# A change to a kernel

A Trainium2 kernel in Tile for eight cores. Each change is traced through the code before it is run; then its result is given, and at the end why.

## The inputs

From the reference program:

~~~python
D_MODEL = 1024
BATCH = 1
SEQ = 256
DEPTH = 2
CHUNK = 64
HEAD_DIM = 64
EPS = 1e-6
ATTN_HEADS = 8
ATTN_WIDTH = ATTN_HEADS * HEAD_DIM
LEFT_CHUNKS = 8
BAND_CHUNKS = LEFT_CHUNKS + 1
BAND_LEN = BAND_CHUNKS * CHUNK
MAX_REL = 128
REL_TABLE = MAX_REL + CHUNK
SSM_WIDTH = D_MODEL // 4
SSM_GROUP = 16
SSM_GROUPS = SSM_WIDTH // SSM_GROUP
SSM_STATE = 64
DT_MIN = 1e-3
DT_MAX = 1e-1
RET_HEADS = 4
RET_WIDTH = RET_HEADS * HEAD_DIM
ROPE_BASE = 10000.0
MIX_WIDTH = ATTN_WIDTH + SSM_WIDTH + RET_WIDTH
IN_WIDTH = 3 * ATTN_WIDTH + SSM_WIDTH + 4 * RET_WIDTH
N_GROUPS = 4
EXPERTS_PER_GROUP = 8
N_EXPERTS = N_GROUPS * EXPERTS_PER_GROUP
TOP_K = 2
EXPERT_FF = 256
kernel_name = "hybrid_streaming_encoder_hmoe"
~~~

The reference program's inputs, by name, type and shape, before any split over the cores:

~~~text
x: bfloat16 [1, 256, 1024]
c: bfloat16 [1, 1024]
norm1_g: bfloat16 [2, 1024]
norm2_g: bfloat16 [2, 1024]
w_ada: bfloat16 [2, 1024, 6144]
b_ada: bfloat16 [2, 6144]
w_in: bfloat16 [2, 1024, 2816]
attn_rel_bias: bfloat16 [2, 8, 192]
ssm_a_re: bfloat16 [2, 16, 64]
ssm_a_im: bfloat16 [2, 16, 64]
ssm_log_dt: bfloat16 [2, 16]
ssm_b_re: bfloat16 [2, 16, 64, 16]
ssm_b_im: bfloat16 [2, 16, 64, 16]
ssm_c_re: bfloat16 [2, 16, 16, 64]
ssm_c_im: bfloat16 [2, 16, 16, 64]
ssm_d: bfloat16 [2, 256]
ssm_w_glu: bfloat16 [2, 256, 256]
ssm_b_glu: bfloat16 [2, 256]
ret_gn_g: bfloat16 [2, 256]
w_out: bfloat16 [2, 1024, 1024]
moe_w_group: bfloat16 [2, 1024, 4]
moe_b_group: bfloat16 [2, 4]
moe_w_expert: bfloat16 [2, 1024, 32]
moe_b_expert: bfloat16 [2, 32]
moe_w_gate: bfloat16 [2, 32, 1024, 256]
moe_w_up: bfloat16 [2, 32, 1024, 256]
moe_w_down: bfloat16 [2, 32, 256, 1024]
final_g: bfloat16 [1024]
~~~

## The kernel

This version passes the check below. Parts that the changes do not touch are left out, as marked.

~~~python
import math
import numpy as np
import ml_dtypes
import concourse.bass as bass
from concourse import mybir
BF = mybir.dt.bfloat16
F32 = mybir.dt.float32
I32 = mybir.dt.int32
E = mybir.EngineType
A = mybir.ActivationFunctionType
O = mybir.AluOpType
X = mybir.AxisListType.X
RG = [list(range(8))]
CORES = ("core_a", "core_b", "hbm")
EPS = 1e-6
MAGIC = 12582912.0
C1 = 6.28125
C2 = 2.0 * math.pi - C1
TWO_PI = 6.2831845
CAP = 64
def input_shard_spec():
    return {
# ... lines 23 to 51 left out
    lg = np.log1p(-np.exp2(-5.0 - np.arange(4)))
# ... lines 53 to 60 left out
def kernel(tc, ins, outs):
# ... lines 62 to 66 left out
    scr = nc.dram_tensor("rb_scratch", [2, 512], BF)
    pid = nc.sync.partition_id()
    V, S, G, PE, SP = nc.vector, nc.scalar, nc.gpsimd, nc.tensor, nc.sync
    sync = mybir.DependencyInfo(mybir.DependencyClass.Sync, mybir.DependencyReason.DATA)
    def tt(o, a, b, op, e=None):
        return (e or V).tensor_tensor(out=o, in0=a, in1=b, op=op)
    def ts(o, a, s1, op0, s2=None, op1=None, e=None):
        kw = {} if op1 is None else dict(op1=op1)
        return (e or V).tensor_scalar(out=o, in0=a, scalar1=s1, scalar2=s2, op0=op0, **kw)
    def stt(o, a, s, b, op0, op1):
        return V.scalar_tensor_tensor(out=o, in0=a, scalar=s, in1=b, op0=op0, op1=op1)
    with (
# ... lines 79 to 82 left out
    ):
        def ps(dt=F32, name="ps"):
            return pm.tile([128, 512 if dt == F32 else 1024], dt, name=name, tag="ps")
        modp = [kp.tile([128, 8, n], F32, name=f"modp{i}") for i, n in enumerate((16, 32, 16, 32))]
        yts = [kp.tile([128, 2, 32], BF, name=f"yts{l}") for l in range(2)]
        h2k = [[kp.tile([128, 2, 512], BF, name=f"h2k{l}{j}") for j in range(2)] for l in range(2)]
        msk = [kp.tile([128, 2, 4], BF, name=f"msk{l}") for l in range(2)]
        cwk = [kp.tile([128, 2, 4], BF, name=f"cwk{l}") for l in range(2)]
        mrv = [[kp.tile([128, 8, 64], BF, name=f"mrv{l}{j}") for j in range(4)] for l in range(2)]
        prv = [[kp.tile([128, 8, 64], BF, name=f"prv{l}{j}") for j in range(4)] for l in range(2)]
        hT1 = [[kp.tile([128, 4, 256], BF, name=f"hT1_{l}{j}") for j in range(2)] for l in range(2)]
        fin = [kp.tile([128, 2, 256], BF, name=f"fin{j}") for j in range(4)]
        wrt = kp.tile([128, 8, 2, 36], BF, name="wrt")
        shared = [wrt[:]] + [t[:] for t in modp + yts + sum(prv, []) + sum(h2k, []) + msk + cwk + sum(mrv, []) + hT1[0] + hT1[1] + fin]
        with tc.collective(replica_groups=RG, shared_outs=shared, sems=len(shared)) as cc:
            nsem = [0]
            def xchg(dst, src, **kw):
                sem = cc.sems[nsem[0]]
                nsem[0] += 1
                inc = cc.remote_dma_broadcast_einops(dst, src, remote_sem=sem, **kw)
                cc.wait_inc(sem, inc, acquire=[dst])
            paced = []
            WINDOW = 6
            def pload(o, i):
                d = SP.dma_start(out=o, in_=i)
                if len(paced) >= WINDOW:
                    tc.add_manual_dep(d.ins, paced[-WINDOW].ins.name, sync, reason="pace")
                paced.append(d)
                return d
            ccol = kp.tile([128, 1], BF, name="ccol")
            SP.dma_start(out=ccol[:], in_=ins["c"][:, :].rearrange("o p -> p o"))
            wada = kp.tile([128, 6144], BF, name="wada", tag="wada")
            SP.dma_start(out=wada[:, 0:2048], in_=ins["w_ada"][0, :, 0:2048])
            xown = kp.tile([32, 1024], BF, name="xown")
            cst = kp.tile([128, 768], BF, name="cst")
            SP.dma_start(out=cst[:, 0:256], in_=cst_d[:, 0:256])
            SP.dma_start(out=xown[:], in_=ins["x"][0, bass.ds(pid * 32, 32), :])
            rb = kp.tile([2, 192], BF, name="rb")
            bgl = kp.tile([1, 2, 256], BF, name="bgl")
            are = kp.tile([128, 2], BF, name="are")
            aim = kp.tile([128, 2], BF, name="aim")
            ldt = kp.tile([128, 2], BF, name="ldt")
# ... lines 125 to 129 left out
            dmy = kp.tile([128, 4], F32, name="dmy")
            epst = kp.tile([128, 1], F32, name="epst")
            V.memset(dmy[:], 0.0)
            econ = kp.tile([128, 2], F32, name="econ")
            G.memset(econ[:], math.e)
            V.memset(epst[:], EPS)
            nhalf = kp.tile([128, 2], F32, name="nhalf")
            V.memset(nhalf[:], -0.5)
            onesrow = kp.tile([1, 32], BF, name="onesrow")
            V.memset(onesrow[:], 1.0)
            bbs = [kp.tile([128, 2, 128], BF, name=f"bb{l}") for l in range(2)]
            for l in range(2):
                V.memset(bbs[l][:], 0.0)
            cb = kp.tile([32, 2, 2, 128], BF, name="cb")
# ... lines 144 to 146 left out
            perm = kp.tile([128, 128], BF, name="perm")[:]
            anti = kp.tile([128, 128], BF, name="anti")[:]
            masked = kp.tile([1, 128], BF, name="masked")
            V.memset(masked[:], 0.0)
            V.memset(masked[:, 0:64], -30000.0)
            row64 = kp.tile([1, 64], BF, name="row64")
            V.memset(row64[:], 1.0)
            trow = kp.tile([128, 256], BF, name="trow")[:]
            slot = kp.tile([128, 4 * CAP], BF, name="slot")[:]
            full = kp.tile([128, 128], BF, name="full")[:]
            tri = kp.tile([128, 128], BF, name="tri")[:]
            G.iota(trow, pattern=[[1, 256]], base=0, channel_multiplier=0, allow_small_or_imprecise_dtypes=True)
            win = [kp.tile([128, 8, 448], BF, name="win", tag="win")]
# ... lines 160 to 176 left out
            rowsA = kp.tile([96, 128], BF, name="rowsA")
            SP.dma_start(out=rowsA[:], in_=ins["b_ada"][:, :].rearrange("l (j p) -> (l j) p", p=128))
            rowsB = kp.tile([40, 128], BF, name="rowsB")
# ... lines 180 to 183 left out
            rbx = kp.tile([2, 512], BF, name="rbx")
            hk = [kp.tile([128, 384], BF, name=f"hk{l}") for l in range(2)]
            br = kp.tile([128, 2, 2, 16], BF, name="br")
            dd = kp.tile([32, 2], BF, name="dd")
            dec = kp.tile([128, 384], BF, name="dec")
            wrs = kp.tile([128, 2, 36], BF, name="wrs")
            gng = kp.tile([128, 2, 32], BF, name="gng")
            gnh = kp.tile([128, 2, 32], F32, name="gnh")
            mod = kp.tile([128, 96], F32, name="mod")
            bada = kp.tile([128, 96], F32, name="bada")
            gvec = kp.tile([128, 40], F32, name="gvec")
            scal = kp.tile([128, 4, 8], F32, name="scal")
            cond = kp.tile([128, 1], BF, name="cond")
            small = lambda nm: kp.tile([128, 2], F32, name=nm)
            mark = {}
            fills = []
            def fill():
                if fills:
                    next(fills[0], None)
            def mod_send(i, w, c0, n, split=None, e=None):
                p = ps(name="pmod")
                def mm(a, b):
                    for j in range(a, b):
                        PE.matmul(p[:, j:j + 1], lhsT=w[:, (c0 % 48 + j) * 128:(c0 % 48 + j + 1) * 128],
                                  rhs=cond[:], start=True, stop=True)
                mm(0, split or n)
                m = kp.tile([128, n], F32, name=f"mods{i}")
                def go():
                    if split:
                        mm(split, n)
                    last = S.copy(out=m[:], in_=p[:, 0:n]) if e is S else V.tensor_copy(m[:], p[:, 0:n])
                    xchg(modp[i][:], m[:], repeat="R p f -> S p R f")
                    return last
                return go
            def mod_recv(i, c0, n):
                V.tensor_reduce(out=mod[:, c0:c0 + n], in_=modp[i][:].rearrange("p r j -> p j r"), axis=X, op=O.add)
                fill()
                tt(mod[:, c0:c0 + n], mod[:, c0:c0 + n], bada[:, c0:c0 + n], O.add)
                fill()
            def make_scale(l, which):
                sc = mod[:, l * 48 + which * 24 + 8: l * 48 + which * 24 + 16]
                stt(scal[:, l * 2 + which, :], sc, 1.0, gvec[:, which * 16 + l * 8: which * 16 + l * 8 + 8], O.add, O.mult)
                fill()
                return scal[:, l * 2 + which, :], mod[:, l * 48 + which * 24: l * 48 + which * 24 + 8]
            def warm(n):
                pw = ps(name="pw")
                for i in range(n):
                    PE.matmul(pw[:, 0:256], lhsT=ident, rhs=cst[:, 0:256], start=(i == 0), stop=(i == n - 1))
            def norm(xT, scale_shift, outs_bf, nwarm=0, r_first=False, reload=A.Exp, pre=None):
                sq = wk.tile([128, 8, 32], BF, name="nsq")
# ... lines 234 to 242 left out
                m = wk.tile([128, 32], F32, name="nms")
                S.activation(out=m[:], in_=p[:, 0:32], func=A.Sqrt, bias=epst[:])
                xs = wk.tile([128, 8, 32], F32, name="nxs")
                r = wk.tile([128, 32], F32, name="nrs")
# ... lines 247 to 264 left out
                xr = [wk.tile([128, 4, 32], F32, name=f"nxr{j}") for j in range(2)]
# ... lines 266 to 276 left out
            def send_h1(l, xT, reload=A.Exp, pre=None):
                def ss():
                    if l == 0:
                        mod_recv(0, 0, 16)
                    else:
                        return sc1
                    return make_scale(l, 0)
                h1b = [kp.tile([128, 4, 32], BF, name=f"h1b{l}{j}") for j in range(2)]
                last = norm(xT, ss, [t[:] for t in h1b], nwarm=(24 if l == 0 else 10), r_first=(l == 0), reload=reload, pre=pre)
                for j in range(2):
                    xchg(hT1[l][j][:], h1b[j][:], repeat="R p k t -> S p k (R t)")
                return last
            cosT, ssA, ssB = [], [], []
            def ssm_tables(l, inter=iter(())):
                for _ in ssm_tables2(l, inter):
                    pass
                return tabfin[0]
            tabfin = []
            def ssm_tables2(l, inter=iter(())):
                c2 = kp.tile([128, 512], BF, name=f"cosT{l}")
                s2 = kp.tile([128, 512], BF, name=f"sinA{l}")
                s3 = kp.tile([128, 512], BF, name=f"sinB{l}")
                jobs = [(c2[:, 0:256], 0.25), (s2[:, 0:256], 0.0)]
                fs = [wk.tile([128, 256], F32, name=f"scf256{i}", tag=f"scf256{i}") for i in range(2)]
                ks = [wk.tile([128, 256], F32, name=f"sck256{i}", tag=f"sck256{i}") for i in range(2)]
# ... lines 302 to 315 left out
                def fin():
                    G.tensor_copy(c2[:, 256:512], c2[:, 0:256])
                    ts(s2[:, 256:512], s2[:, 0:256], -1.0, O.mult, e=G)
                    G.tensor_copy(s3[:, 0:256], s2[:, 0:256])
                    G.tensor_copy(s3[:, 256:512], s2[:, 0:256])
                tabfin.append(fin)
            def ssm_weights(l):
                bb = bbs[l]
                t1 = wk.tile([128, 2, 16], F32, name="bt1")
                t2 = wk.tile([128, 2, 16], F32, name="bt2")
                ts(t1[:], br[:, l], wr[:, l:l + 1], O.mult)
                ts(t2[:], br[:, l], wi[:, l:l + 1], O.mult)
                for g in range(2):
                    q = slice(g * 64, (g + 1) * 64)
                    o = bb[q].rearrange("p j (c f) -> p j c f", c=4)[:, :, :, g * 16:(g + 1) * 16]
                    four = lambda x: x.unsqueeze(1).to_broadcast([64, 4, 16])
                    tt(o[:, 0], four(t1[q, 0, :]), four(t2[q, 1, :]), O.subtract)
                    tt(o[:, 1], four(t1[q, 1, :]), four(t2[q, 0, :]), O.add)
            def ssm_weights_t(l):
                bb = bbs[l]
                p = ps(BF)
                bT = kp.tile([128, 256], BF, name=f"bT{l}")
# ... lines 338 to 341 left out
                cT = kp.tile([128, 3, 32], BF, name=f"cT{l}")
# ... lines 343 to 348 left out
            def ssm_skip(l):
                p = ps()
                PE.matmul(p[:, 0:32], lhsT=rep4[:], rhs=dgo[l][:], start=True, stop=True)
                dg = kp.tile([128, 32], BF, name=f"dg{l}")
                return dg, lambda: V.tensor_copy(dg[:], p[:, 0:32])
            def attn_bias(l):
                p = ps()
                PE.matmul(p[:, 0:256], lhsT=anti, rhs=hk[l][:, 128:384], start=True, stop=False)
                PE.matmul(p[:, 256:512], lhsT=anti, rhs=hk[l][:, 0:256], start=False, stop=False)
                for c in (64, 448):
                    PE.matmul(p[:, c:c + 64], lhsT=masked[:], rhs=row64[:], start=False, stop=(c == 448))
                b = kp.tile([128, 512], BF, name=f"bias{l}")
                if l == 0:
                    S.copy(out=b[:], in_=p[:])
                else:
                    V.tensor_copy(b[:], p[:])
                return b
            S.activation(out=dmy[0:1, 0:1], in_=dmy[0:1, 1:2], func=A.Tanh)
            th = kp.tile([128, 1], F32, name="cth")
            S.activation(out=th[:], in_=ccol[:], func=A.Tanh, scale=0.5)
            cf = kp.tile([128, 1], F32, name="cf")
# ... lines 370 to 381 left out
            def behind(x):
                def ld(o, i):
                    d = SP.dma_start(out=o, in_=i)
                    tc.add_manual_dep(d.ins, x.ins.name, sync, reason="behind the exchange")
                return ld
            load_win(0, behind(last), range(2, 5))
            SP.dma_start(out=wada[:, 2048:3072], in_=ins["w_ada"][0, :, 2048:3072])
            xT = kp.tile([128, 8, 32], F32, name="xT0")
# ... lines 390 to 393 left out
            def rows_in():
                pT = ps(BF)
                PE.transpose(pT[:, 0:96], rowsA[:], ident[0:96, 0:96])
                PE.transpose(pT[:, 96:136], rowsB[:], ident[0:40, 0:40])
                mark["pT"] = pT
# ... lines 399 to 441 left out
            def load_rbb():
                G.dma_start(out=rbb[:, :, 0:4], in_=ins["moe_b_group"][:, :].unsqueeze(0))
                G.dma_start(out=rbb[:, :, 4:36], in_=ins["moe_b_expert"][:, :].unsqueeze(0))
# ... lines 445 to 480 left out
            rbb = kp.tile([1, 2, 36], BF, name="rbb")
            def load_wada(l, c0, n, after=None):
                for c in range(c0, c0 + n, 1024):
                    d = pload(wada[:, c:c + 1024], ins["w_ada"][l, :, c:c + 1024])
                    if after is not None:
                        tc.add_manual_dep(d.ins, after.ins.name, sync, reason="behind the exchange")
            def load_mid(l, hook=None):
                wr = kp.tile([96, 1024], BF, name="wor", tag="wor")
                wo = kp.tile([128, 2, 1024], BF, name="wo", tag="wo")
                wg = kp.tile([128, 2, 256], BF, name="wglu", tag="wglu")
                pload(wr[0:64, :], ins["w_out"][l, bass.ds(pid * 64, 64), :])
                pload(wr[64:96, :], ins["w_out"][l, bass.ds(pid * 32 + 768, 32), :])
                if hook is not None:
                    hook()
                pload(wg[:], ins["ssm_w_glu"][l].rearrange("(q h) f -> q h f", h=2))
                for h in range(2):
                    pload(wo[:, h, :], ins["w_out"][l, 512:768].rearrange("(q h) f -> q h f", h=2)[:, h, :])
                return wr, wo, wg
            mguA = kp.tile([128, 4, 8, 2, 256], BF, name="mgu")
            mdA = kp.tile([128, 4, 2, 1024], BF, name="md")
# ... lines 501 to 518 left out
            rep4 = kp.tile([32, 128], BF, name="rep4")
            dgo = [kp.tile([32, 32], BF, name=f"dgo{l}") for l in range(2)]
            def pool_tables(part):
                if part == 1:
                    G.affine_select(out=tri, in_=full, pattern=[[1, 128]], compare_op=O.is_ge, fill=0.0, base=0, channel_multiplier=-1)
                    G.iota(slot, pattern=[[0, 4], [1, CAP]], base=1, channel_multiplier=0, allow_small_or_imprecise_dtypes=True)
                    return
                G.tensor_copy(rep4[:].rearrange("p (c m) -> p c m", c=4), ident[0:32, 0:32].unsqueeze(1).to_broadcast([32, 4, 32]))
                for l in range(2):
                    ts(dgo[l][:], ident[0:32, 0:32], dd[:, l:l + 1], O.mult, e=G)
# ... lines 529 to 532 left out
            def mixers(l, hT, w, send):
                def rhs(k):
                    return hT[k // 4][:, k % 4, :]
# ... lines 536 to 538 left out
                def proj(p_, n, c, k0):
                    for k in range(k0, k0 + 4):
                        PE.matmul(p_[0:n, 0:256], lhsT=w[:, k, c:c + n], rhs=rhs(k), start=(k == 0), stop=(k == 7))
                proj(prq, 128, 128, 0)
                def proj_u(k0):
                    for k in range(k0, k0 + 4):
                        PE.matmul(pu[(k % 4) * 32:(k % 4 + 1) * 32, 0:256], lhsT=w[:, k, 416:448], rhs=rhs(k),
                                  start=(k < 4), stop=(k >= 4))
                proj_u(0)
                proj(prq, 128, 128, 4)
                rq = wk.tile([128, 256], BF, name="rq")
# ... lines 550 to 554 left out
                u_ = wk.tile([128, 256], BF, name="u_")
# ... lines 556 to 565 left out
                r0 = wk.tile([128, 256], BF, name="r0")
                r1 = wk.tile([128, 256], BF, name="r1")
                tt(r0[:], rq[:], ct, O.mult)
                tt(r1[:], psw[:, 0:256], st, O.mult)
                q_ = wk.tile([64, 256], BF, name="q_")
                k_ = wk.tile([64, 256], BF, name="k_")
                b_ = wk.tile([128, 512], BF, name="b_", tag="b_")
# ... lines 573 to 578 left out
                qr = wk.tile([64, 256], BF, name="qr")
                kr = wk.tile([64, 256], BF, name="kr")
# ... lines 581 to 583 left out
                z0 = wk.tile([128, 512], BF, name="z0", tag="z0")
                z1 = wk.tile([128, 512], BF, name="z1", tag="z1")
                z = wk.tile([128, 512], BF, name="z", tag="z")
                x0 = wk.tile([128, 512], BF, name="x0", tag="x0")
                x1 = wk.tile([128, 512], BF, name="x1", tag="x1")
# ... lines 589 to 593 left out
                def token_major(i):
                    for k in range(8):
                        PE.matmul(ptm[:, i * 256:i * 256 + 160], lhsT=rhs(k)[:, i * 128:(i + 1) * 128],
                                  rhs=w[:, k, 256:416], start=(k == 0), stop=(k == 7))
# ... lines 598 to 606 left out
                innf = wk.tile([128, 384], F32, name="innf")
# ... lines 608 to 620 left out
                def scan(j):
                    c = slice(j * 256, (j + 1) * 256)
                    V.tensor_tensor_scan(out=z[:, c], data0=rr[:, l:l + 1].to_broadcast([128, 256]),
                                         data1=pz[:, c], initial=0.0, op0=O.mult, op1=O.add)
                inn = wk.tile([128, 384], BF, name="inn")
                tt(inn[:], innf[:], dec[:], O.mult, e=G)
                mx = wk.tile([128, 2], F32, name="mx")
                V.reduce_max(out=mx[:, 0:1], in_=pssc[:, 0:128], axis=X, negate=True)
                V.reduce_max(out=mx[:, 1:2], in_=pssc[:, 256:512], axis=X, negate=True)
                P_ = wk.tile([128, 384], BF, name="P_")
                sm = wk.tile([128, 2], F32, name="sm")
# ... lines 632 to 634 left out
                dgs = wk.tile([128, 2, 128], BF, name="dgs")
                V.reciprocal(out=sm[:], in_=sm[:])
                scan(1)
                vv = wk.tile([128, 2, 160], BF, name="vv")
                S.copy(out=vv[:], in_=ptm3[:, :, 0:160])
                gt = wk.tile([128, 2, 32], F32, name="gt")
# ... lines 641 to 645 left out
                gg = wk.tile([128, 2, 32], F32, name="gg")
# ... lines 647 to 651 left out
                mv = wk.tile([128, 2, 2], F32, name="mv")
                st6 = [wk.tile([128, 6], F32, name=f"st6{i}") for i in range(2)]
                vr = wk.tile([128, 2], F32, name="vr")
                rs = wk.tile([128, 2], F32, name="rs")
# ... lines 656 to 670 left out
                PT = wk.tile([128, 384], BF, name="PT")
                V.tensor_copy(PT[:], ppt[:, 0:384])
                warm(2)
                (msend if l == 0 else msend3)()
                if l == 0:
                    xchg(wrt[:], wrs[:], repeat="R p l f -> S p R l f")
                    pool_tables(1)
                    load_rbb()
                yr = wk.tile([128, 2, 32], F32, name="yr")
                for i in range(2):
                    stt(yr[:, i, :], pyr[:, i * 64:i * 64 + 32], mv[:, i, 0:1], gt[:, i, :], O.subtract, O.mult)
                yg = wk.tile([128, 2, 32], BF, name="yg")
                tt(yg[:], yr[:], rs[:].unsqueeze(2).to_broadcast([128, 2, 32]), O.mult)
                warm(3)
                pya = ps(name="pya")
                PE.matmul(pya[0:64, 0:256], lhsT=vv[:, 0, 0:64], rhs=PT[:, 0:256], start=True, stop=False)
                PE.matmul(pya[0:64, 128:256], lhsT=vv[:, 1, 0:64], rhs=PT[:, 256:384], start=False, stop=True)
                warm(2)
                pyt = ps(BF, name="pyt")
                for i in range(2):
                    PE.transpose(pyt[64:96, i * 128:(i + 1) * 128], yg[:, i, :], ident)
                warm(1)
                ycat = wk.tile([96, 256], BF, name="ycat")
                S.copy(out=ycat[0:64, :], in_=pya[0:64, 0:256])
# ... lines 695 to 699 left out
                py = ps(name="py")
# ... lines 701 to 705 left out
                ysT = wk.tile([32, 256], BF, name="ysT")
# ... lines 707 to 709 left out
            yb = kp.tile([128, 8, 32], BF, name="yb")
            for l in range(2):
                def send(src):
                    xchg(yts[l][:], src[:], rearrange="R (p h) (S t) -> S (R p) h t", sizes=dict(p=16, t=32, h=2))
                ycat = mixers(l, hT1[l], win[l], send)
                wor, wo, wglu = mid
                for j in range(4):
# ... lines 717 to 721 left out
                    psrc = wk.tile([128, 2, 8, 32], BF, name="psrc", tag=f"psrc{j}")
                    mark["ys"] = (V.tensor_copy if j % 2 == 0 else S.copy)(out=psrc[:].rearrange("p k s t -> p (k s t)"), in_=pa[:])
                    xchg(prv[l][j][:].rearrange("p r (k t) -> p r k t", k=2), psrc[:], rearrange="R p k S t -> S p R k t")
                for c in chunks[16:28]:
                    d = pload(*c)
                    tc.add_manual_dep(d.ins, mark["ys"].ins.name, sync, reason="behind the exchange")
                shh = wk.tile([128, 8], BF, name="shh")
                shl = wk.tile([128, 8], BF, name="shl")
                s_, sh_ = scal[:, l * 2 + 1, :], mod[:, l * 48 + 24: l * 48 + 32]
                def mod_mid():
                    mod_recv(1 + 2 * l, 16 + 48 * l, 32)
                    make_scale(l, 1)
                    V.tensor_copy(shh[:], sh_)
                    tt(shl[:], sh_, shh[:], O.subtract)
# ... lines 736 to 741 left out
                ysh = wk.tile([128, 2, 32], F32, name="ysh")
                ts(ysh[:], ys[:], 0.5, O.mult)
                for m in range(2):
                    for g in range(2):
                        PE.matmul(pg[:, m * 32:(m + 1) * 32], lhsT=wglu[:, g, m::2], rhs=ys[:, g, :],
                                  start=False, stop=(m == 1 and g == 1))
                def psum_in(j, r0=0):
                    for r in range(r0, 8):
                        PE.matmul(po[j // 2][:, (j % 2) * 64:(j % 2 + 1) * 64], lhsT=ident, rhs=prv[l][j][:, r, :],
                                  start=(j % 2 == 0 and r == 0), stop=(j == 3 and r == 7))
                sg = wk.tile([128, 64], F32, name="sg")
                S.activation(out=sg[:], in_=pg[:, 0:64], func=A.Tanh, scale=0.5)
                ys2 = wk.tile([128, 2, 32], BF, name="ys2")
                stt(ys2[:], sg[:].rearrange("p (a b) -> p a b", a=2), 1.0, ysh[:], O.add, O.mult)
                S.activation(out=dmy[0:1, 0:1], in_=sg[0:1, 0:1], func=A.Sqrt, scale=0.0)
                psum_in(0)
                psum_in(1)
# ... lines 759 to 772 left out
                pcs = wk.tile([32, 36], F32, name="pcs")
                xT1 = kp.tile([128, 8, 32], F32, name=f"x1T{l}")
                qs = [slice(4 * j, 4 * j + 4) for j in range(2)]
                for j in range(2):
                    g1 = mod[:, l * 48 + 16 + 4 * j: l * 48 + 20 + 4 * j].unsqueeze(2).to_broadcast([128, 4, 32])
                    tt(xT1[:, qs[j]], po[j][:, 0:128].rearrange("p (k t) -> p k t", k=4), g1, O.mult)
                    tt(xT1[:, qs[j]], xT1[:, qs[j]], xT[:, qs[j]], O.add)
                sq = wk.tile([128, 8, 32], BF, name="nsq")
                pn = ps(name="pn")
                pt = ps(name="pt")
                for j in range(2):
# ... lines 784 to 786 left out
                    for k in range(4 * j, 4 * j + 4):
                        PE.matmul(pn[:, 0:32], lhsT=ones, rhs=sq[:, k, :], start=(k == 0), stop=(k == 7))
                S.copy(out=pcs[:], in_=pc[0:32, 0:36])
                xs = wk.tile([128, 8, 32], F32, name="nxs")
                xh = wk.tile([128, 8, 32], BF, name="xh")
                xl = wk.tile([128, 8, 32], BF, name="xl")
# ... lines 793 to 798 left out
                m = wk.tile([128, 33], F32, name="nmr")
                S.activation(out=m[0:32, 32:33], in_=pt[0:32, 0:1], func=A.Sqrt, bias=epst[0:32, :])
                S.activation(out=m[:, 0:32], in_=pn[:, 0:32], func=A.Sqrt, bias=epst[:])
                r = wk.tile([32, 1], F32, name="nrr")
                V.reciprocal(out=r[:], in_=m[0:32, 32:33])
                S.activation(out=dmy[0:1, 1:2], in_=m[0:1, 0:1], func=A.Exp, scale=0.0)
                pr = ps(name="pr")
                for k in range(8):
                    PE.matmul(pr[0:32, 0:36], lhsT=xh[:, k, :], rhs=wrt[:, k, l, :], start=(k == 0), stop=False)
                for k in range(8):
                    PE.matmul(pr[0:32, 0:36], lhsT=xl[:, k, :], rhs=wrt[:, k, l, :], start=False, stop=(k == 7))
                warm(4)
                h2b = kp.tile([128, 8, 32], BF, name=f"h2b{l}")
                xr = [wk.tile([128, 4, 32], F32, name=f"nxr{j}") for j in range(2)]
# ... lines 813 to 816 left out
                tt(h2b[:, qs[0]], xr[0][:], xs[:, qs[0]], O.add)
                tt(h2b[:, qs[1]], xr[1][:], xs[:, qs[1]], O.add, e=G)
                lg = wk.tile([32, 36], F32, name="lg")
                stt(lg[:], pr[0:32, 0:36], r[:], pcs[:], O.mult, O.add)
                gm = wk.tile([32, 8], F32, name="gm")
                V.reduce_max(out=gm[:, 0:1], in_=lg[:, 0:4], axis=X)
                mk = wk.tile([32, 4], F32, name="mk")
                ts(mk[:], lg[:, 0:4], gm[:, 0:1], O.is_ge, -1.0, O.add)
                em = wk.tile([32, 4, 8], F32, name="em")
                stt(em[:], mk[:].unsqueeze(2).to_broadcast([32, 4, 8]), 1e30,
                    lg[:, 4:36].rearrange("p (g e) -> p g e", g=4), O.mult, O.add)
                em2 = em[:].rearrange("p g e -> p (g e)")
                ts(gm[:, 1:2], gm[:, 0:1], -1.0, O.mult)
                m8 = wk.tile([32, 8], F32, name="m8")
# ... lines 831 to 834 left out
                h2t = [wk.tile([32, 512], BF, name=f"h2t{j}") for j in range(2)]
                mks = kp.tile([32, 32], BF, name=f"mks{l}")
                ts(mks[:], em2, m8[:, 1:2], O.is_ge)
                xchg(msk[l][:], mks[:], rearrange="R (h p) (S e) -> S (R p) h e", sizes=dict(p=16, e=4))
                ts(gm[:, 4:5], m8[:, 0:1], -1.0, O.mult)
                warm(7)
                ge = wk.tile([32, 4], F32, name="ge")
                ee = wk.tile([32, 32], F32, name="ee")
                last = S.activation(out=h2t[0][:], in_=pk[0][0:32, 0:512], func=A.Copy, scale=r[:])
                xchg(h2k[l][0][:], h2t[0][:], repeat="R (h p) f -> S (R p) h f", sizes=dict(p=16))
                ts(h2t[1][:], pk[1][0:32, 0:512], r[:], O.mult)
                xchg(h2k[l][1][:], h2t[1][:], repeat="R (h p) f -> S (R p) h f", sizes=dict(p=16))
                S.activation(out=ge[:], in_=lg[:, 0:4], func=A.Exp, bias=gm[:, 1:2], accum_out=gm[:, 2:3])
                S.activation(out=ee[:], in_=em2, func=A.Exp, bias=gm[:, 4:5])
                S.activation(out=dmy[0:1, 2:3], in_=ee[0:1, 0:1], func=A.Silu, scale=0.0)
                for c in chunks[28:]:
                    d = pload(*c)
                    tc.add_manual_dep(d.ins, last.ins.name, sync, reason="behind the exchange")
                if l == 0:
                    wada = kp.tile([128, 6144], BF, name="wada", tag="wada")
                    win.append(kp.tile([128, 8, 448], BF, name="win", tag="win"))
# ... lines 856 to 863 left out
                warm(6)
                sl = wk.tile([128, 8], F32, name="sl")
                oh = wk.tile([128, 2, 4, CAP], BF, name="oh")
                def one_hot(h):
                    tt(oh[:, h], slot.rearrange("p (e c) -> p e c", e=4),
                       sl[:, h * 4:h * 4 + 4].unsqueeze(2).to_broadcast([128, 4, CAP]), O.is_equal)
# ... lines 870 to 872 left out
                cw = wk.tile([32, 32], F32, name="cw")
                stt(cw[:], em2, m8[:, 1:2], ee[:], O.is_ge, O.mult)
                V.reduce_sum(out=gm[:, 3:4], in_=cw[:], axis=X)
                tt(gm[:, 3:4], gm[:, 3:4], gm[:, 2:3], O.mult)
                ov = wk.tile([128, 1], F32, name="ov")
                V.reduce_max(out=ov[:], in_=pp[:, 8:12], axis=X)
                V.reciprocal(out=gm[:, 3:4], in_=gm[:, 3:4])
                ovi = wk.tile([128, 1], I32, name="ovi")
                ts(ovi[:], ov[:], float(CAP) + 0.5, O.is_gt)
                cwb = kp.tile([32, 32], BF, name=f"cwb{l}")
                ts(cwb[:], cw[:], gm[:, 3:4], O.mult)
                xchg(cwk[l][:], cwb[:], rearrange="R (h p) (S e) -> S (R p) h e", sizes=dict(p=16, e=4))
                pgt = [ps(name=f"pgt{j}") for j in range(4)]
# ... lines 886 to 892 left out
                hc = [wk.tile([128, 2, 256], BF, name=f"hc{j}", tag=("b_", "z0", "z1", "z")[j]) for j in range(4)]
                for j in range(4):
                    o, i_ = hc[j][:].rearrange("p a b -> p (a b)"), pgt[j][:]
                    if j % 2 == 1:
                        V.tensor_copy(o, i_)
                    else:
                        S.copy(out=o, in_=i_)
                flag = nc.values_load(ovi[0:1, 0:1], engines=[E.PE, E.DVE, E.Activation, E.SP, E.Pool],
                                      min_val=0, max_val=1, skip_runtime_bounds_check_because="a comparison gives 0 or 1")
                woh = wk.tile([128, 2, 4, CAP], BF, name="woh")
                ohT = wk.tile([128, 2, 256], BF, name="ohT")
                def scatter_matrix():
                    for h in range(2):
                        tt(woh[:, h], oh[:, h], cwk[l][:, h, :].unsqueeze(2).to_broadcast([128, 4, CAP]), O.mult, e=G)
                    pot = ps(BF, name="pot")
                    for a in range(2):
                        for h in range(2):
                            PE.transpose(pot[:, (a * 2 + h) * 128:(a * 2 + h + 1) * 128],
                                         woh[:, h, 2 * a:2 * a + 2, :].rearrange("p e c -> p (e c)"), ident)
                    for a in range(2):
                        S.copy(out=ohT[:, a, :].rearrange("p (s h q) -> p h s q", s=8, h=2),
                               in_=pot[:, a * 256:(a + 1) * 256].rearrange("p (h s q) -> p h s q", h=2, s=8))
                def gate_up(e, between=None):
                    gu = moew[e][0]
                    pgu = ps(name="pgu")
                    for k in range(8):
                        if k == 4 and between is not None:
                            between()
                        for q in range(2):
                            for ft in range(2):
                                PE.matmul(pgu[:, q * 128 + ft * CAP:q * 128 + (ft + 1) * CAP],
                                          lhsT=gu[:, k, q, ft * 128:(ft + 1) * 128],
                                          rhs=hc[k // 2][:, k % 2, e * CAP:(e + 1) * CAP],
                                          start=(k == 0 and q == 0 and ft == 0), stop=(k == 7 and q == 1 and ft == 1))
                    a0 = wk.tile([128, 128], F32, name="a0", bufs=2)
                    S.activation(out=a0[:], in_=pgu[:, 0:128], func=A.Silu)
                    a1 = wk.tile([128, 2, CAP], BF, name="a1", bufs=3)
                    tt(a1[:].rearrange("p a b -> p (a b)"), a0[:], pgu[:, 128:256], O.mult)
                    return a1
                def down(a, pair, py2):
                    for n in range(2):
                        for i in range(2):
                            for ft in range(2):
                                PE.matmul(py2[n][i * CAP:(i + 1) * CAP, :], lhsT=pair[i][:, ft, :],
                                          rhs=moew[2 * a + i][1][:, ft, n * 512:(n + 1) * 512],
                                          start=(ft == 0), stop=(ft == 1))
                def y_evac(py2, a):
                    y_ = [wk.tile([128, 512], BF, name=f"yy{a}{n}", tag=("x0", "x1", "scf2560", "sck2560")[a * 2 + n]) for n in range(2)]
                    V.tensor_copy(y_[0][:], py2[0][:])
                    S.copy(out=y_[1][:], in_=py2[1][:])
                    return y_
                def scatter(y_, a, acc):
                    for m in range(8):
                        PE.matmul(acc[m // 2][:, (m % 2) * 256:(m % 2 + 1) * 256],
                                  lhsT=y_[m // 4][:, (m % 4) * 128:(m % 4 + 1) * 128], rhs=ohT[:, a, :],
                                  start=(a == 0 and m % 2 == 0), stop=(a == 1 and m % 2 == 1))
                hTf = kp.tile([128, 8, 2, 128], BF, name="hTf")
                def overflow(acc):
                    ovw = wk.tile([128, 2, 4], F32, name="ovw")
                    ts(ovw[:].rearrange("p h e -> p (h e)"), sl[:], float(CAP) + 0.5, O.is_gt)
                    tt(ovw[:], ovw[:], cwk[l][:], O.mult)
                    for a in range(2):
                        pz = ps(BF, name="pz")
                        for k in range(4):
                            for h in range(2):
                                PE.transpose(pz[:, (k * 2 + h) * 128:(k * 2 + h + 1) * 128],
                                             h2k[l][a][:, h, k * 128:(k + 1) * 128], ident)
                        V.tensor_copy(hTf[:, 4 * a:4 * a + 4].rearrange("p k h q -> p (k h q)"), pz[:])
                    with tc.For_i(0, 4, 1) as e:
                        one = bass.ds(e, 1)
                        aT = wk.tile([128, 2, 8, 2, 16], BF, name="aT")
                        for h in range(2):
                            pgu = ps(name="pgu")
                            for k in range(8):
                                PE.matmul(pgu[:], lhsT=hTf[:, k, h, :], rhs=mguA[:, one, k].rearrange("p o a f -> p (o a f)"),
                                          start=(k == 0), stop=(k == 7))
                            o0 = wk.tile([128, 256], F32, name="o0")
                            o1 = wk.tile([128, 256], BF, name="o1")
                            S.activation(out=o0[:], in_=pgu[:, 0:256], func=A.Silu)
                            stt(o1[:], o0[:], ovw[:, h, one], pgu[:, 256:512], O.mult, O.mult)
                            pz = ps(BF, name="pz")
                            for ft in range(2):
                                PE.transpose(pz[:, ft * 128:(ft + 1) * 128], o1[:, ft * 128:(ft + 1) * 128], ident)
                            V.tensor_copy(aT[:, :, :, h, :], pz[:, 0:256].rearrange("p (f s q) -> p f s q", f=2, s=8))
                        for ft in range(2):
                            for m in range(8):
                                PE.matmul(acc[m // 2][:, (m % 2) * 256:(m % 2 + 1) * 256],
                                          lhsT=mdA[:, one, ft, m * 128:(m + 1) * 128].rearrange("p o f -> p (o f)"),
                                          rhs=aT[:, ft].rearrange("p s h q -> p (s h q)"), start=False, stop=False)
# ... lines 982 to 986 left out
                if l == 0:
                    for _ in tab1:
                        break
                a_2 = gate_up(2)
                down(0, (a_0, a_1), py2)
                y0 = y_evac(py2, 0)
                scatter_matrix()
                acc = []
                def scatter0():
                    acc.extend(ps(name=f"acc{j}") for j in range(4))
                    scatter(y0, 0, acc)
                if l == 0:
                    for _ in tab1:
                        pass
                    ssm_weights(1)
                a_3 = gate_up(3)
                scatter0()
                with tc.If(flag > 0):
                    overflow(acc)
                py3 = [ps(name=f"py3{n}") for n in range(2)]
                down(1, (a_2, a_3), py3)
                y1 = y_evac(py3, 1)
                scatter(y1, 1, acc)
                if l == 0:
                    go = mod_send(2, wada, 48, 16)
                g2o = l * 48 + 40
                xT2 = kp.tile([128, 8, 32], F32, name=f"x2T{l}")
                for j in range(4):
                    msrc = wk.tile([128, 2, 8, 32], BF, name=f"msrc{j}", tag=f"msrc{j % 2}", bufs=2)
                    src = acc[j][:].rearrange("p (k s t) -> p k s t", k=2, s=8)
                    if j % 2 == 0:
                        last = tt(msrc[:], src, mod[:, g2o + 2 * j:g2o + 2 * j + 2].unsqueeze(2).unsqueeze(3).to_broadcast([128, 2, 8, 32]), O.mult)
                    else:
                        for k in range(2):
                            m = 2 * j + k
                            if m == 7:
                                last = ts(msrc[:, k], src[:, k], mod[:, g2o + m:g2o + m + 1], O.mult)
                            else:
                                S.activation(out=msrc[:, k], in_=src[:, k], func=A.Copy, scale=mod[:, g2o + m:g2o + m + 1])
                    xchg(mrv[l][j][:].rearrange("p r (k t) -> p r k t", k=2), msrc[:], rearrange="R p k S t -> S p R k t")
                if l == 0:
                    go()
                    tabfin[1]()
                    def pl2(o, i):
                        d = pload(o, i)
                        tc.add_manual_dep(d.ins, last.ins.name, sync, reason="behind the exchange")
                    pl2(hk[1][:], hks[1])
                    load_wada(1, 2048, 4096)
                if l == 0:
                    ssmw.append(ssm_weights_t(1))
                warm(6)
                S.activation(out=dmy[0:1, 2:3], in_=msrc[0:1, 1, 0, 0:1], func=A.Sqrt, scale=0.0)
                sqf = wk.tile([128, 8, 32], BF, name="nsq") if l == 1 else None
                for j in range(2):
                    pz = ps(name="pz")
                    for i in range(2):
                        for r in range(8):
                            PE.matmul(pz[:, i * 64:(i + 1) * 64], lhsT=ident, rhs=mrv[l][2 * j + i][:, r, :],
                                      start=(i == 0 and r == 0), stop=(i == 1 and r == 7))
                    tt(xT2[:, 4 * j:4 * j + 4, :], pz[:, 0:128].rearrange("p (k t) -> p k t", k=4), xT1[:, 4 * j:4 * j + 4, :], O.add)
                    if l == 1:
                        q = slice(4 * j, 4 * j + 4)
# ... lines 1049 to 1054 left out
                if l == 0:
                    last = send_h1(1, xT)
                    load_win(1, pl2, range(5, 9))
                    bias.append(attn_bias(1))
                    skips.append(ssm_skip(1))
                    skips[1][1]()
                    warm(6)
                    mid = load_mid(1)
                    moew, chunks = moe_chunks(1)
# ... lines 1064 to 1067 left out
            def ytr_(j):
                for k in range(4):
                    PE.transpose(pys[j][0:32, k * 128:(k + 1) * 128], yb[:, 4 * j + k, :], ident)
# ... lines 1071 to 1074 left out
            rf = wk.tile([32, 2], F32, name="rf")
            S.activation(out=rf[:, 0:1], in_=pn[0:32, 0:1], func=A.Sqrt, bias=epst[0:32, :])
            V.reciprocal(out=rf[:, 1:2], in_=rf[:, 0:1])
            yo = [kp.tile([32, 256], BF, name=f"yo{j}") for j in range(4)]
            for j in (0, 2, 1, 3):
                src = pys[j // 2][0:32, (j % 2) * 256:(j % 2 + 1) * 256]
                if j < 2:
                    ts(yo[j][:], src, rf[:, 1:2], O.mult)
                else:
                    S.activation(out=yo[j][:], in_=src, func=A.Copy, scale=rf[:, 1:2])
            for j in (0, 2, 1, 3):
                xchg(fin[j][:], yo[j][:], repeat="R (p h) f -> S (R p) h f", sizes=dict(p=16))
                (SP if j < 2 else S).dma_start(out=out[0].rearrange("(q h) f -> q h f", h=2)[:, :, 256 * j:256 * j + 256], in_=fin[j][:])
~~~

## The check

Each version is built for the chip and then run in the instruction-level simulator with its race detector on. The run must end, and the outputs must be finite and agree with the reference within bounds. A version can fail by a data race, a semaphore race, a deadlock, NaN or inf, wrong values, a read of memory that it has not written, or a refusal by the build. The simulator fills memory that was never written with NaN and refuses most reads of bytes that still belong to an earlier tile. Tile gives a tile its slot at its first write; tiles of one tag take their slots in the order in which the code first writes them, while other ready work may be reordered; a deadlock over slots is found when the kernel is built. The race detector takes semaphore waits and drains, with what follows from them, as order. Queue order serves between TensorE's matmuls and transposes, except in the row-tile case below; on another engine it does not order a compute instruction's write after an earlier compute instruction's read, whatever the distance. It also counts as data races, when nothing orders them, two engines on one PSUM bank and 32-partition quadrant, reads included; two matmuls from different row tiles of one tiling mode into one bank and quadrant; and two Pool instructions in which different Q7 cores both read or both write the same 16 partitions, the cores being counted from each operand's start partition. A wait on an engine's compute instruction covers its earlier compute instructions. Most reads of SBUF or PSUM bytes last written under another tensor's name are refused, padding included.

## Change 1, to the kernel above

~~~diff
--- before.py
+++ after.py
@@ -807,17 +807,17 @@
                     PE.matmul(pr[0:32, 0:36], lhsT=xh[:, k, :], rhs=wrt[:, k, l, :], start=(k == 0), stop=False)
                 for k in range(8):
                     PE.matmul(pr[0:32, 0:36], lhsT=xl[:, k, :], rhs=wrt[:, k, l, :], start=False, stop=(k == 7))
-                warm(4)
+                warm(2)
                 h2b = kp.tile([128, 8, 32], BF, name=f"h2b{l}")
                 xr = [wk.tile([128, 4, 32], F32, name=f"nxr{j}") for j in range(2)]
                 mb = m[:, 0:32].unsqueeze(1).to_broadcast([128, 4, 32])
                 shb = [sh_[:, q].unsqueeze(2).to_broadcast([128, 4, 32]) for q in qs]
                 tt(xr[0][:], shb[0], mb, O.mult)
                 tt(xr[1][:], shb[1], mb, O.mult, e=G)
+                lg = wk.tile([32, 36], F32, name="lg")
+                stt(lg[:], pr[0:32, 0:36], r[:], pcs[:], O.mult, O.add)
                 tt(h2b[:, qs[0]], xr[0][:], xs[:, qs[0]], O.add)
                 tt(h2b[:, qs[1]], xr[1][:], xs[:, qs[1]], O.add, e=G)
-                lg = wk.tile([32, 36], F32, name="lg")
-                stt(lg[:], pr[0:32, 0:36], r[:], pcs[:], O.mult, O.add)
                 gm = wk.tile([32, 8], F32, name="gm")
                 V.reduce_max(out=gm[:, 0:1], in_=lg[:, 0:4], axis=X)
                 mk = wk.tile([32, 4], F32, name="mk")
@@ -826,7 +826,6 @@
                 stt(em[:], mk[:].unsqueeze(2).to_broadcast([32, 4, 8]), 1e30,
                     lg[:, 4:36].rearrange("p (g e) -> p g e", g=4), O.mult, O.add)
                 em2 = em[:].rearrange("p g e -> p (g e)")
-                ts(gm[:, 1:2], gm[:, 0:1], -1.0, O.mult)
                 m8 = wk.tile([32, 8], F32, name="m8")
                 V.max(out=m8[:], in_=em2)
                 pk = [ps(BF, name=f"pk{j}") for j in range(2)]
@@ -836,6 +835,7 @@
                 mks = kp.tile([32, 32], BF, name=f"mks{l}")
                 ts(mks[:], em2, m8[:, 1:2], O.is_ge)
                 xchg(msk[l][:], mks[:], rearrange="R (h p) (S e) -> S (R p) h e", sizes=dict(p=16, e=4))
+                ts(gm[:, 1:2], gm[:, 0:1], -1.0, O.mult)
                 ts(gm[:, 4:5], m8[:, 0:1], -1.0, O.mult)
                 warm(7)
                 ge = wk.tile([32, 4], F32, name="ge")
@@ -861,7 +861,7 @@
                 PE.matmul(pp[:, 4:8], lhsT=full, rhs=msk[l][:, 0, :], start=False, stop=False)
                 PE.matmul(pp[:, 8:12], lhsT=full, rhs=msk[l][:, 0, :], start=False, stop=False)
                 PE.matmul(pp[:, 8:12], lhsT=full, rhs=msk[l][:, 1, :], start=False, stop=True)
-                warm(6)
+                warm(4)
                 sl = wk.tile([128, 8], F32, name="sl")
                 oh = wk.tile([128, 2, 4, CAP], BF, name="oh")
                 def one_hot(h):
@@ -951,8 +951,9 @@
                     ovw = wk.tile([128, 2, 4], F32, name="ovw")
                     ts(ovw[:].rearrange("p h e -> p (h e)"), sl[:], float(CAP) + 0.5, O.is_gt)
                     tt(ovw[:], ovw[:], cwk[l][:], O.mult)
+                    pgu = ps(name="pgu")
+                    pz = ps(BF, name="pz")
                     for a in range(2):
-                        pz = ps(BF, name="pz")
                         for k in range(4):
                             for h in range(2):
                                 PE.transpose(pz[:, (k * 2 + h) * 128:(k * 2 + h + 1) * 128],
@@ -962,7 +963,6 @@
                         one = bass.ds(e, 1)
                         aT = wk.tile([128, 2, 8, 2, 16], BF, name="aT")
                         for h in range(2):
-                            pgu = ps(name="pgu")
                             for k in range(8):
                                 PE.matmul(pgu[:], lhsT=hTf[:, k, h, :], rhs=mguA[:, one, k].rearrange("p o a f -> p (o a f)"),
                                           start=(k == 0), stop=(k == 7))
@@ -970,7 +970,6 @@
                             o1 = wk.tile([128, 256], BF, name="o1")
                             S.activation(out=o0[:], in_=pgu[:, 0:256], func=A.Silu)
                             stt(o1[:], o0[:], ovw[:, h, one], pgu[:, 256:512], O.mult, O.mult)
-                            pz = ps(BF, name="pz")
                             for ft in range(2):
                                 PE.transpose(pz[:, ft * 128:(ft + 1) * 128], o1[:, ft * 128:(ft + 1) * 128], ident)
                             V.tensor_copy(aT[:, :, :, h, :], pz[:, 0:256].rearrange("p (f s q) -> p f s q", f=2, s=8))
@@ -1001,10 +1000,10 @@
                     ssm_weights(1)
                 a_3 = gate_up(3)
                 scatter0()
+                py3 = [ps(name=f"py3{n}") for n in range(2)]
+                down(1, (a_2, a_3), py3)
                 with tc.If(flag > 0):
                     overflow(acc)
-                py3 = [ps(name=f"py3{n}") for n in range(2)]
-                down(1, (a_2, a_3), py3)
                 y1 = y_evac(py3, 1)
                 scatter(y1, 1, acc)
                 if l == 0:
@@ -1019,10 +1018,7 @@
                     else:
                         for k in range(2):
                             m = 2 * j + k
-                            if m == 7:
-                                last = ts(msrc[:, k], src[:, k], mod[:, g2o + m:g2o + m + 1], O.mult)
-                            else:
-                                S.activation(out=msrc[:, k], in_=src[:, k], func=A.Copy, scale=mod[:, g2o + m:g2o + m + 1])
+                            last = S.activation(out=msrc[:, k], in_=src[:, k], func=A.Copy, scale=mod[:, g2o + m:g2o + m + 1])
                     xchg(mrv[l][j][:].rearrange("p r (k t) -> p r k t", k=2), msrc[:], rearrange="R p k S t -> S p R k t")
                 if l == 0:
                     go()
~~~

### Trace

1. Hunks in the diff's order.
- `warm(4)` becomes `warm(2)`: one `ps` tile, fewer matmuls.
- `lg` and its `stt` move above the two `h2b` adds: `pr`, `r`, `pcs`, `lg`.
- The write of `gm[:, 1:2]` moves from before `V.max` to after the `msk` exchange.
- `warm(6)` becomes `warm(4)`.
- In `overflow`, `pgu` and `pz` become one tile each, made before the loops (tag `ps`).
- `py3` and `down(1, ...)` move in front of `tc.If`.
- The m == 7 slice of `msrc` goes from VectorE to ScalarE, and `last` becomes an activation.

2. Warm-ups. `start=(i == 0), stop=(i == n - 1)` gives (True, False), (False, True) for n=2; n=4 also opens and closes its group. Nobody reads `pw`, so only the count changes.

3. Does the early `stt(lg[:], pr[0:32, 0:36], r[:], pcs[:], ...)` read anything unwritten? `pr` closes with the `xl` matmul at k=7, above it. `r` comes from the reciprocal and `pcs` from the `S.copy`, both earlier. It has one PSUM tensor input, one SBUF input and an SBUF scalar, all at partition 0, which is legal. Could VectorE now block PE in a circle? `pr` needs `xh`, `xl` and `wrt`, none of which needs `h2b`, and the `h2b` adds do not need `lg`. The chain has no back edge.

4. `gm[:, 1:2]`: its source `gm[:, 0:1]` comes from `reduce_max` and is not overwritten. Its reader is `bias=gm[:, 1:2]` in the `ge` activation, after `warm(7)` and the sends. The moved write still stands above that in the code, so Tile derives the VectorE-to-ScalarE wait. The lines between use `m8`, `em2`, `pk` and `mks`. Closed by the printed order.

5. Slots at the `If`. `ps` tiles are [128, 512] F32 or [128, 1024] BF, 2 KiB, one bank each; the Trainium skill gives eight banks per partition. First writes run: `pgu` of `gate_up(3)`, `acc` 0..3, `py3` 0..1, then in the branch `pz`, then `pgu`. The `acc` tiles live past the branch (4); `py3` lives until `y_evac` after it (2); the branch's `pz` and `pgu` add 2. The sum is 8. Would a ninth be held? `py2` ends at `y_evac(py2, 0)`, `pot` at the `ohT` copies, the gate's `pgu` at the `a1` multiply, `pgt` at `hc`, all written before the branch. `mod_send(2, ...)` opens `pmod` only after `scatter(y1, 1, acc)`. With the old per-trip `ps()` calls collapsed to two tiles, eight banks are enough. The `bufs` of `pm` is in lines left out; with fewer than eight this would be a slot deadlock, but no printed line shows that.

6. Reuse of `pz`. For a=0, eight transposes fill columns 0..1023 and `V.tensor_copy(hTf...)` reads them; for a=1 the same bytes are rewritten. It is the same tile, so Tile records the write after read and PE waits for VectorE. In the loop, trip e=0, h=0 writes `pz[:, 0:256]` after the a=1 copy, and `aT` reads only those 256 columns. h=1 waits for h=0's copy. Columns from 256 up are never read there.

7. Reuse of `pgu`. e=0, h=0: k=0 starts over all 512 columns; ScalarE reads 0:256, then VectorE reads 256:512 needing `o0`, so the two reads of one bank are ordered. h=1 waits for both. From e=0 to e=1, and up to e=3, the back edge drains and synchronises all engines. Is a first write inside the inner block a fault? `hTf`, made outside the `If` and first written inside it, has that shape already; for the For body no printed line decides further. Nothing stale is read.

8. `down(1, ...)` before the branch. `a_2` and `a_3` exist; `a1` has bufs=3 and `a_3` takes the slot of `a_0`, freed by `down(0, ...)`. The weights `moew[2]` and `moew[3]` are not written in the branch. `py3` halves are partitions 0-63 and 64-127, whole quadrants, each restarting at ft=0. Overflow's `start=False` matmuls go to the `acc` banks, so no group's bits are cleared by `py3`. `scatter(y1, 1, acc)` still follows the overflow additions.

9. `msrc`. `last` is bound at j=3, k=1 to an activation, still the final write of `msrc`; `pl2` uses `last.ins`. ScalarE alone reads `acc[3]`, with the same Copy and scale as its siblings. The later Sqrt dummy reads `msrc[0:1, 1, 0, 0:1]`, written now on its own engine; Tile tracks that read as well.

10. Weighing: no fault found. The riskiest new access is the shared `pgu`/`pz` with `py3` live across the branch; it is carried by the count 4+2+2=8 and Tile's same-tile dependencies. The forecast is a pass, with the unseen `bufs` and the handling of a tile first written in the loop as remaining doubt.

Verdict before the run: it passes the check (chance of passing: 82 in 100).

### Result

The version passed the check.

## Why change 1 passed

A near version deadlocked:

~~~text
concourse.bass_interp.DeadlockException: Deadlock detected!
Tile pz_1277 (needed by I-1273, BassTileConditionalBlock from kernel.py::1006) is waiting for a slot of tag 'ps' of pool 'mm' (bufs=8); only 6 of that tag's slots are held (by acc0_1251, acc1_1252, acc2_1253, acc3_1254, py30_1263, py31_1264), but this control-flow block can't start until as many are free as its body uses.
If the tiles on a line above must be live at the same time, raise bufs= for their tag or give some of them another tag.
Core 0, ins I-1362, InstTensorCopy from kernel.py::941 deadlocked waiting for instruction I-1273, BassTileConditionalBlock from kernel.py::1006 to start in instruction I-1362
[cut]
~~~

From that version to this one:

~~~diff
--- before.py
+++ after.py
@@ -952,6 +952,7 @@
                     ts(ovw[:].rearrange("p h e -> p (h e)"), sl[:], float(CAP) + 0.5, O.is_gt)
                     tt(ovw[:], ovw[:], cwk[l][:], O.mult)
+                    pgu = ps(name="pgu")
+                    pz = ps(BF, name="pz")
                     for a in range(2):
-                        pz = ps(BF, name="pz")
                         for k in range(4):
                             for h in range(2):
@@ -963,5 +964,4 @@
                         aT = wk.tile([128, 2, 8, 2, 16], BF, name="aT")
                         for h in range(2):
-                            pgu = ps(name="pgu")
                             for k in range(8):
                                 PE.matmul(pgu[:], lhsT=hTf[:, k, h, :], rhs=mguA[:, one, k].rearrange("p o a f -> p (o a f)"),
@@ -971,5 +971,4 @@
                             S.activation(out=o0[:], in_=pgu[:, 0:256], func=A.Silu)
                             stt(o1[:], o0[:], ovw[:, h, one], pgu[:, 256:512], O.mult, O.mult)
-                            pz = ps(BF, name="pz")
                             for ft in range(2):
                                 PE.transpose(pz[:, ft * 128:(ft + 1) * 128], o1[:, ft * 128:(ft + 1) * 128], ident)
~~~

The place most likely to break is the slot count when `with tc.If(flag > 0)` starts. Moving `py3` and `down(1, (a_2, a_3), py3)` in front of it leaves `acc` (4) and `py3` (2) held: `acc` until the `msrc` multiplies and activations after `scatter(y1, 1, acc)` have read it, `py3` until `y_evac(py3, 1)`. The near version's message lists exactly these 6 of `bufs=8` as held, so 2 were free. It also states the deciding rule: the block "can't start until as many are free as its body uses".

The near version's body called `ps()` inside its loops: `pz` in the `a` loop, `pgu` and another `pz` in the `h` loop. Its need therefore exceeded 2; the exact number is not printed. `py30_1263` and `py31_1264` are freed only after the block, and the copy I-1362 (likely the one in `y_evac`) waited for I-1273 to start. Nothing could move. That is a deadlock over slots that Tile finds at build, so nothing reaches a chip.

Here `pgu = ps(name="pgu")` and `pz = ps(BF, name="pz")` stand once before the loops, so the body needs 2, and 4+2+2=8 fits. Same-tile dependencies order their reuse. The kernel before the change allocated `py3` after the block, so only the 4 `acc` slots were held there.

The trace in hindsight. The forecast was right, and step 5 decided it: it counted `acc` 4, `py3` 2 and the branch's `pz` and `pgu` 2, sum 8, and named a slot deadlock as the danger. Step 5 left the pool's `bufs` open; the message prints `bufs=8`, so the margin is zero but sufficient. Step 7 left open whether `pgu`, first written inside the `For_i` body, is a fault; the pass settles that for the build, while no printed line shows that the simulated run entered the branch. Step 8 relied on left-out lines for `a_0`, `a_1` and `moew`. The trace did not state the rule that the message prints, that a control-flow block can't start until as many slots are free as its body uses, which makes the single allocation matter here.

To carry over. When work is moved in front of a Tile `If`, count the slots of each tag held across the block and add what its body uses: if the sum is within `bufs`, as 4+2+2=8 is here, the block can start. Tiles allocated inside the body's loops can raise that need above what one reused tile takes.
